# A change to a kernel

A Trainium2 kernel in raw Bass. Each change is traced through the code before it is run; then its result is given, and at the end why.

## The inputs

From the reference program:

~~~python
D_MODEL = 1024
BATCH = 1
SEQ = 256
DEPTH = 4
N_MIXERS = 3
BLOCK = 128
ROPE_THETA = 10000.0
NORM_EPS = 1e-6
A_HEADS = 8
A_HEAD_DIM = D_MODEL // (2 * A_HEADS)
A_V_DIM = 2 * A_HEAD_DIM
A_IN = 4 * A_HEADS * A_HEAD_DIM + A_HEADS * A_V_DIM
B_HEADS = 16
B_HEAD_DIM = D_MODEL // B_HEADS
B_IN = 3 * B_HEADS * B_HEAD_DIM
C_HEADS = 16
C_KV_HEADS = 2
C_GROUP = C_HEADS // C_KV_HEADS
C_HEAD_DIM = 64
WINDOW = 128
C_IN = (C_HEADS + 2 * C_KV_HEADS) * C_HEAD_DIM
ROPE_DIM = 64
FFN_HIDDEN = -(-8 * D_MODEL // (3 * 256)) * 256
N_A = (DEPTH + 2) // 3
N_B = (DEPTH + 1) // 3
N_C = DEPTH // 3
DEPTH_2 = 1
PLE_DIM = 256
HEAD_DIM = 64
ATTN_WIDTH = D_MODEL // 2
ATTN_HEADS = ATTN_WIDTH // HEAD_DIM
SSM_WIDTH = D_MODEL - ATTN_WIDTH
SSM_GROUP = 16
SSM_GROUPS = SSM_WIDTH // SSM_GROUP
SSM_STATE = 64
MIX_WIDTH = ATTN_WIDTH + SSM_WIDTH
IN_WIDTH = 4 * ATTN_WIDTH + 2 * SSM_WIDTH
DILATED_CONFIGS = ((128, 1), (512, 4), (2048, 16))
BLOCK_Q = 128
EPS = 1e-6
DT_MIN = 1e-3
def setup_inputs(seed=0):
    out = dict(first_inputs(seed))
    for name, value in second_inputs(seed + 1).items():
        if name != "x":
            out[name + "_2"] = value
    return out
def setup_inputs(seed=0):
    import zlib
    import numpy as np
    out = dict(_drawn_inputs(seed))
    spreads = {}
    factors = {'c_sinks': 3.933,
     'mix_norm_2': 8.0,
     'q_norm_2': 8.0,
     'k_norm_2': 8.0,
     'lambda_re_2': 64.0,
     'lambda_im_2': 64.0,
     'log_dt_2': 64.0,
     'b_re_2': 64.0,
     'b_im_2': 64.0,
     'c_re_2': 64.0,
     'c_im_2': 64.0,
     'w_glu_2': 4.431,
     'b_glu_2': 64.0,
     'ple_norm_2': 64.0,
     'p_2': 2.914,
     'w_ple_gate_2': 4.347,
     'w_ple_proj_2': 2.92}
    for name, (base, spread) in spreads.items():
        noise = np.random.default_rng([zlib.crc32(name.encode()), seed]).standard_normal(out[name].shape)
        drawn = base * np.exp(spread * noise) if base else spread * noise
        out[name] = __import__('jax').numpy.asarray(drawn.astype(out[name].dtype))
    for name, factor in factors.items():
        out[name] = (out[name] * factor).astype(out[name].dtype)
    return out
~~~

## The kernel

This version passes the check below. Parts that the changes do not touch are left out, as marked.

~~~python
import math
from contextlib import ExitStack
import numpy as np
import concourse.bass as bass
from concourse import mybir
F32 = mybir.dt.float32
F32R = mybir.dt.float32r
I32 = mybir.dt.int32
ALU = mybir.AluOpType
ACT = mybir.ActivationFunctionType
AX = mybir.AxisListType.X
P = 128
TOK = 256
M = TOK // P
D = 1024
KT = D // P
HALF = 32
HD = 64
FFN = 2816
FCH = 256
NCH = FFN // FCH
RING = 3
UNIT = 2048
# ... lines 24 to 34 left out
CONSTS = {}
# ... lines 36 to 56 left out
    at = 0
# ... lines 58 to 72 left out
LAYERS = ["diff", "stick", "window", "diff"]
D_ORDER = (0, 2, 1, 3, 4, 5)
D_GROUPS = (("q", 0), ("k", 0), ("q", 2), ("k", 2), ("q", 4), ("q", 6), ("k", 4), ("k", 6))
# ... lines 76 to 101 left out
    first, second = col_units(D)
# ... lines 103 to 107 left out
    for li, kind in enumerate(LAYERS):
# ... lines 109 to 112 left out
        for _ in range(NCH - 1):
# ... lines 114 to 119 left out
    return sum(len(c) for c in (col_units(MIXER[kind]["cols"]) if kind == "dilated" else in_chunks(kind)))
def build(nc, a, out, layers=DEPTH):
    ctx = ExitStack()
    with ctx:
# ... lines 124 to 128 left out
        w_head = sb("w_head", [P, RING, UNIT], F32R)
        w_rest = sb("w_rest", [P, RING, UNIT], F32R)
        x = sb("x", [P, M, D])
        tok = sb("tok", [P, M, D])
# ... lines 133 to 229 left out
        ps = ctx.enter_context(nc.psum_tensor("ps", [P, 8, 512], F32))
# ... lines 231 to 243 left out
        head_done = sem("head_done")
        rest_done = sem("rest_done")
        unit_used = sem("unit_used")
# ... lines 247 to 253 left out
        bank_ready = sem("bank_ready")
# ... lines 255 to 263 left out
        xt_ready = sem("xt_ready")
        xt_head_done = sem("xt_head_done")
        xt_rest_done = sem("xt_rest_done")
# ... lines 267 to 272 left out
        hidt_head = sem("hidt_head")
        hidt_rest = sem("hidt_rest")
# ... lines 275 to 310 left out
        wt_done = sem("wt_done")
# ... lines 312 to 332 left out
        layer_names = LAYERS[:layers]
# ... lines 334 to 354 left out
        def quarters(u):
            return 4 * u if u <= FIRST_RAW else 4 * (u - RAW_UNITS)
        TURNS = sum({"diff": 8, "stick": 8, "window": 5}[k] for k in layer_names) + 9
        GLU_AT = ((4, 0), (5, 0), (7, 0), (7, TOK))
        def glu_bank(j):
            bank, at = GLU_AT[j]
# ... lines 361 to 365 left out
        def pieces(u):
            row, k0, kt = WEIGHTS[u]
            if row is None:
                return [(slice(1024 * h, 1024 * h + 1024), None, 2) for h in range(2)]
            n = UNIT // kt
            return [(slice(n * t, n * t + n), gain_t[:, k0 + t, row:row + 1], 1 if n == 512 else t % 2) for t in range(kt)]
        def acc_bank(kind, m, c):
            return {"diff": 2 + 2 * m + c, "stick": 2 + m + 2 * c, "window": C_ACC[m, c]}[kind]
        def closing(kind, u):
            if kind == "ffn":
# ... lines 376 to 381 stand in the diff
            return (q_t if what == "q" else k_t)[:, first:first + 2, :]
# ... lines 383 to 386 left out
        def diff_o(t):
            bank, at = (t // 2, 256 * (t % 2)) if t < 4 else ((0, 256 * (t % 2)) if t < 6 else (1, 0) if t == 6 else (6, 0))
# ... lines 389 to 393 left out
        def win_o(t):
            at = 256 * (t % 2)
# ... lines 396 to 547 left out
            pool.tensor_copy(ident_r[:, :], C("ident"))
# ... lines 549 to 601 left out
        def _(act):
            n = dict(turn=0, xt=0, sq=0, bank=0, rstd=0, x=0, pair=0, o=0, oa=0, chain=0, ffn=0)
            scratch = []
            def square(src, accum, over=None):
                if scratch:
                    act.wait_ge(*scratch.pop())
                if over is None:
                    n["chain"] += 1
# ... lines 610 to 616 stand in the diff
                assert not raw_unit(u)
# ... lines 618 to 624 stand in the diff
                    if count:
                        ins.then_inc(head_done, count)
            def entry(by_half, split=None, norm=True, groups=range(4), there=None):
                for g in groups:
                    n["xt"] += 1
                    act.wait_ge(xt_ready, n["xt"])
                    act.activation(group(xt_head, g, by_half), group_bank(g, by_half), ACT.Copy).then_inc(xt_head_done, 1)
                    if g == 1 and split is not None:
                        head(split)
                if norm:
                    square_of_x(0, there)
                    square_of_x(1, there)
            def square_of_x(m, there=None):
                if n["x"]:
                    act.wait_ge(x_ready, n["x"] - 4 + (there or (2, 4))[m])
                else:
                    act.wait_ge(x_in[m], 16)
                n["sq"] += 1
                square(x[:, m, :], sq4[:, m, 0:1], (sq_done, n["sq"]))
            def squares_of(some):
                for m, c, bank, ready in some:
                    act.wait_ge(*(ready if isinstance(ready, tuple) else (bank_ready, n["bank"] + ready)))
                    n["sq"] += 1
                    square(ps[:, bank, :], sq4[:, m, c:c + 1], (sq_done, n["sq"]))
# ... lines 649 to 664 left out
            def window(u):
# ... lines 666 to 710 left out
                spread_out(6)
# ... lines 712 to 735 stand in the diff
                def chunk_out(j):
# ... lines 737 to 789 left out
                spread_out(7)
# ... lines 791 to 798 stand in the diff
                return close("diff", u)
            def stick(u):
# ... lines 801 to 857 left out
                head(u + 12 + RING)
# ... lines 859 to 868 stand in the diff
                    if bank:
# ... lines 870 to 873 left out
                def hidt(c, more=0):
                    act.wait_ge(hidt_ready, f + c + 1 + more)
                    act.activation(ht_head[:, :, :], ps[:, 6, :].rearrange("p (t c) -> p t c", t=2), ACT.Copy).then_inc(hidt_head, 1)
# ... lines 877 to 891 left out
                    hidt(2, i)
# ... lines 893 to 901 stand in the diff
                    head(u - 2 + RING)
                    these, banks = closing("ffn", u)
                    squares_of(these)
# ... lines 905 to 918 stand in the diff
                        act.wait_ge(*((in_half, j) if j and m == 0 else (unit_used, u + 2 * j + 2)))
                        act.activation(dst[:, m, :], ps[:, m, :], func, scale=rstd_x[:, m:m + 1]).then_inc(in_out, 1)
                def turned(dst, bank, by=1.0):
                    n["turn"] += 1
                    act.wait_ge(turn_ready, n["turn"])
                    act.activation(dst, ps[:, bank, :].rearrange("p (t c) -> p t c", t=2), ACT.Copy, scale=by).then_inc(turn_used, 1)
                def squares(i):
                    act.wait_ge(in_out, 2 * i + 4)
                    for m in range(M):
                        for h in range(8):
                            at = 16 * i + 8 * m + h
# ... lines 930 to 1046 left out
            for li, kind in enumerate(layer_names):
# ... lines 1048 to 1050 left out
                elif kind == "stick":
                    u = stick(u)
# ... lines 1053 to 1059 stand in the diff
            head(u + RING)
            act.preload_act_table_set("sigmoid_and_others")
            act.wait_ge(rstd_done, n["rstd"] + 1)
            for j, first in ((0, u + 2), (1, u + 4)):
                for m in range(M):
                    act.wait_ge(*((bank_ready, n["bank"] + 1) if (j, m) == (1, 0) else (unit_used, first)))
# ... lines 1066 to 1068 left out
        def _(dve):
            n = dict(chain=0, xt=0, sq=0, bank=0, add=0, rstd=0, pair=0, o=0, ffn=0, rope=0)
            def step(ins):
# ... lines 1072 to 1083 stand in the diff
                    if by is None:
                        ins = dve.tensor_tensor(w_rest[:, s, w], w_raw[:, s, w], hd, ALU.subtract)
                    else:
                        ins = dve.scalar_tensor_tensor(w_rest[:, s, w], w_raw[:, s, w], by, hd, ALU.mult, ALU.subtract)
                    if count:
                        ins.then_inc(rest_done, count)
            def xt_rest_of(g, by_half):
                n["xt"] += 1
                dve.wait_ge(xt_head_done, n["xt"])
                dve.tensor_tensor(group(xt_rest, g, by_half), group_bank(g, by_half), group(xt_head, g, by_half).bitcast(F32),
                                  ALU.subtract).then_inc(xt_rest_done, 1)
            def rsqrt(sums, width, count, rows=None):
                v, h, w, y, out_ = (t_[:, 0:width] for t_ in (rows or (ms, rs_h, rs_a, rs_b, rstd)))
# ... lines 1097 to 1120 left out
            def posted(part, squares, last=False):
                m, c, bank, _ = part
                dve.wait_ge(sq_done, squares)
                ins = dve.tensor_tensor(tok[:, m, cols_of(c)], ps[:, bank, :], gain[:, cols_of(c)], ALU.mult)
                if last:
                    ins.then_inc(raw_done, 1)
                return ins
# ... lines 1128 to 1130 left out
            def residual(kind, u, narrow=False):
                these, banks = closing(kind, u)
                at = {p_[0:2]: n["sq"] + 1 + i for i, p_ in enumerate(these)}
                part = {p_[0:2]: p_ for p_ in these}
                dve.wait_ge(gain_in, 16 * (n["add"] + 1))
                posted(part[0, 0], at[0, 0])
                mean_begun(0, at[0, 0])
                rsqrt_half(0, at[0, 1])
# ... lines 1139 to 1164 stand in the diff
                n["sq"] += 4
                if kind != "ffn":
# ... lines 1167 to 1186 left out
            def rope(dst, src, m, heads, added_elsewhere=None):
# ... lines 1188 to 1400 left out
            def window(u):
# ... lines 1402 to 1466 left out
                heads_out(4)
                sums(6)
                xt(2)
                sums(7)
                rest(u + 6 + RING)
                heads_out(6)
                xt(3)
                n["pair"] += 8
                n["o"] += 8
                residual("window", u + 9)
                return u + 9
            def diff(u, li, o_before):
                def chunk_out(j):
                    dve.wait_ge(unit_used, u + 2 * j + 2)
                    w = cols_of(D_ORDER[j])
                    for m in range(M):
                        if n["rope"] >= M:
                            dve.wait_ge(rope_added, n["rope"] - M + 1)
# ... lines 1485 to 1507 left out
                def heads_norm(some):
# ... lines 1509 to 1512 left out
                    for t in range(lo, hi):
                        for m in range(M):
                            at = 2 * (t - lo) + m
# ... lines 1516 to 1537 left out
                heads_norm((4, 7))
# ... lines 1539 to 1546 stand in the diff
                residual("diff", u)
                return u
            def stick(u):
# ... lines 1550 to 1566 left out
                for s in range(12):
# ... lines 1568 to 1581 left out
                    if s == 8:
# ... lines 1583 to 1590 stand in the diff
                f = n["ffn"] * NCH
                def hidden(c, more=0, bank=0):
                    dve.wait_ge(silu_done, f + c + 1 + more)
# ... lines 1594 to 1596 left out
                def hidt(c, more=0):
                    dve.wait_ge(hidt_head, f + c + 1 + more)
# ... lines 1599 to 1620 left out
                rest(v + 5 + RING)
# ... lines 1622 to 1631 stand in the diff
                return u + FFN_UNITS
            dve.wait_ge(gain_turned, 1)
            dve.tensor_copy(gain_t[:, :, 0:MIX_ROW], ps[:, 5, 0:KT * MIX_ROW].rearrange("p (k r) -> p k r", k=KT)).then_inc(gain_there, 1)
# ... lines 1635 to 1692 left out
        def _(pe):
            n = dict(xt=0, turn=0, ev_a=0, ev_v=0, rope=0, tok=0, x=0, o_a=0, o_v=0, pair=0, o=0, ffn=0)
            ident = C("ident")
            def product(out_, kmaj_tiles, t, m, s, off, width, first, last):
                hd, rt = (x_[:, t, P * m:P * m + P] for x_ in kmaj_tiles)
                wh, wr = w_head[:, s, off:off + width], w_rest[:, s, off:off + width]
# ... lines 1699 to 1707 stand in the diff
                        pe.wait_ge(xt_rest_done, n["xt"] - 1)
                    if by_half:
                        blocks = [(4 * (g % 2) + t, g // 2) for t in range(4)]
                    else:
                        blocks = [(2 * g + t, m) for t in range(2) for m in range(M)]
                    for i, (k, m) in enumerate(blocks):
                        last = pe.transpose(ps[:, 6 + g % 2, P * i:P * i + P], (x if by_half else tok)[:, m, P * k:P * k + P], ident)
                    last.then_inc(xt_ready, 1)
# ... lines 1716 to 1728 stand in the diff
                    unit = u + second * half
# ... lines 1730 to 1737 stand in the diff
                    if g == 3 or g == (2 if by_half else 1):
                        last.then_inc(unit_used, 1)
                base = n["xt"]
                transposes(0)
                transposes(1)
                products(0)
# ... lines 1744 to 1754 stand in the diff
                    tiles = [(t, m) for t in range(kt) for m in range(M)]
                    if k0:
                        tiles.sort(key=lambda tm: tm[1])
                    for t, m in tiles:
                        if m == 0:
                            pe.wait_ge(rest_done, quarters(u) + t + 1)
# ... lines 1761 to 1766 left out
            def xs():
                n["x"] += 4
                return [(x_ready, n["x"] - 3 + g) for g in range(4)]
# ... lines 1770 to 1775 left out
            def late_rows_turned():
# ... lines 1777 to 1780 left out
                pe.transpose(ps[:, 5, KT * R:KT * R + PAR], s5_rows, ident[0:PAR, 0:PAR]).then_inc(late_turned, 1)
            def s5_weights_turned(i):
                pe.wait_ge(wide_done, 1)
                for r_ in range(2):
# ... lines 1785 to 1791 stand in the diff
                i_ = MAP * MASKS.index("dilated")
                def half_unit(s, m):
# ... lines 1794 to 1796 left out
                    for t in range(4):
                        pe.wait_ge(rest_done, 4 * (u + s) + t + 1)
# ... lines 1799 to 1998 left out
            def diff(u):
# ... lines 2000 to 2064 left out
                def tok_turned(g):
                    if g == 0:
                        pe.wait_ge(t_done, pair + 7)
                    elif g == 2:
                        pe.wait_ge(e_done, pair + 8)
                    pe.wait_ge(tok_ready, tok_ + (1, 1, 2, 3)[g])
                    for t in range(2):
                        for m in range(M):
                            k = 2 * g + t
                            last = pe.transpose(ps[:, D_XT[g], TOK * t + P * m:TOK * t + P * m + P], tok[:, m, P * k:P * k + P], ident)
                    last.then_inc(xt_ready, 1)
                def out_tile(unit_, c, t, m):
                    return product(ps[:, 2 + 2 * m + c, :], XT, t, m, unit_ % RING, 512 * (t % 4), 512, t == 0, t == KT - 1)
                def out_products(unit_, c, k, m):
                    out_tile(unit_, c, k, m)
                    return out_tile(unit_, c, k + 1, m)
# ... lines 2081 to 2105 left out
                pe.wait_ge(rest_done, 4 * (u + 14))
# ... lines 2107 to 2109 left out
                for k in (0, 2):
                    last = out_products(u + 13, 1, k, 1)
                last.then_inc(unit_used, 1)
# ... lines 2113 to 2130 stand in the diff
                tr, pair, o_, o_v, xt, ev_v = (n[k] for k in ("turn", "pair", "o", "o_v", "xt", "ev_v"))
                i_ = MAP * MASKS.index("window")
                mask = masks_r[:, i_:i_ + MAP]
                def half_unit(s, m):
                    if s >= 2 and m == 0:
                        pe.wait_ge(evac_v, ev_v + s - 1)
# ... lines 2137 to 2142 left out
                def turn_group(i):
                    pe.wait_ge(evac_v, ev_v + i + 1)
                    if i == 4:
                        pe.wait_ge(xt_rest_done, xt + 1)
                    elif i:
                        pe.wait_ge(turn_used, tr + i)
                    for t in range(2):
                        for m in range(M):
                            c = 1280 + P * t if i == 0 else 256 * (i - 1) + P * t
# ... lines 2152 to 2157 stand in the diff
                    half = [slice(HD * c, HD * c + HD) for c in range(2)]
                    for c in range(2):
# ... lines 2160 to 2187 left out
                def tok_turned(g):
                    pe.wait_ge(o_done_v, o_v + 2 * g + 2)
                    if g == 0:
                        pe.wait_ge(turn_used, tr + 4)
                    elif g == 3:
                        pe.wait_ge(t_done, pair + 8)
                    for t in range(2):
                        for m in range(M):
                            k = 2 * g + t
                            last = pe.transpose(ps[:, C_XT[g], TOK * t + P * m:TOK * t + P * m + P], tok[:, m, P * k:P * k + P], ident)
                    last.then_inc(xt_ready, 1)
                def out_tile(unit_, c, t, m):
                    return product(ps[:, acc_bank("window", m, c), :], XT, t, m, unit_ % RING, 512 * (t % 4), 512, t == 0, t == KT - 1)
                def out_products(unit_, c, k, m):
                    out_tile(unit_, c, k, m)
                    return out_tile(unit_, c, k + 1, m)
# ... lines 2204 to 2243 left out
                pe.wait_ge(rest_done, 4 * (u + 8))
                pe.wait_ge(xt_rest_done, xt + 3)
                out_products(u + 7, 0, 4, 0)
                out_tile(u + 7, 0, 4, 1)
                values(6)
# ... lines 2249 to 2263 stand in the diff
                tr, xt, ev_v, ev_a = (n[k] for k in ("turn", "xt", "ev_v", "ev_a"))
                out_of = [(evac_v, ev_v + 1), (evac_a, ev_a + 1), (evac_v, ev_v + 2), (evac_a, ev_a + 2), (evac_a, ev_a + 3), (evac_v, ev_v + 3)]
# ... lines 2266 to 2276 left out
                def turn_group(i):
                    what, first = D_GROUPS[i]
# ... lines 2279 to 2316 left out
                def tok_turned(g):
                    pe.wait_ge(o_taken, (1, 2, 3, 5)[g])
                    if g == 2:
                        pe.wait_ge(stick_e, 8)
                    for t in range(2):
                        for m in range(M):
                            k = 2 * g + t
                            last = pe.transpose(ps[:, B_XT[g], TOK * t + P * m:TOK * t + P * m + P], tok[:, m, P * k:P * k + P], ident)
                    last.then_inc(xt_ready, 1)
                def out_tile(unit_, c, t, m):
                    return product(ps[:, acc_bank("stick", m, c), :], XT, t, m, unit_ % RING, 512 * (t % 4), 512, t == 0, t == KT - 1)
                def out_products(unit_, c, k, m):
                    out_tile(unit_, c, k, m)
                    return out_tile(unit_, c, k + 1, m)
# ... lines 2331 to 2361 left out
                for k in (0, 2):
                    last = out_products(u + 13, 1, k, 1)
                last.then_inc(unit_used, 1)
# ... lines 2365 to 2382 stand in the diff
                f = n["ffn"] * NCH
                def gate_up(u, more=0, bank=0, between=lambda: None):
                    for half in range(2):
                        for t in range(4):
                            pe.wait_ge(rest_done, 4 * (u + half) + t + 1 + more * 4 * RING)
# ... lines 2388 to 2393 left out
                def turn_hidden(c, more=0):
                    pe.wait_ge(hid_done, f + c + 1 + more)
                    for t in range(2):
                        for m in range(M):
                            last = pe.transpose(ps[:, 6, TOK * t + P * m:TOK * t + P * m + P], hid[:, m, P * t:P * t + P], ident)
                    last.then_inc(hidt_ready, 1)
                def down_product(u, t, m, j, of=HT, first=False, last_=False):
                    return product(ps[:, 2 + 2 * m + j, :], of, t, m, u % RING, 1024 * t + 512 * j, 512, first and t == 0, last_ and t == 1)
                def down(u, c, more=0, first=False):
# ... lines 2403 to 2406 left out
                    for t, m, j in tiles:
                        if first and (t, m, j) == (0, 1, 0):
                            pe.wait_ge(hid_done, f + 2)
                        if (m, j) == (0, 0):
# ... lines 2411 to 2417 stand in the diff
                        pe.wait_ge(rest_done, 4 * u + 2 * t + 2)
                        for j in range(2):
                            down_product(u, t, 0, j)
                    turn_hidden(NCH - 1)
# ... lines 2422 to 2436 stand in the diff
                    down_product(v, 1, 1, 1, LAST_HT, last_=True).then_inc(unit_used, 1)
                gate_up(u + 2, bank=4, between=lambda: turn_hidden(0))
                down(u + 4, 0, first=True)
                turn_hidden(1)
                with pe.Fori(0, NCH - 3) as i:
                    gate_up(u + 5, i)
                    down(u + 7, 1, i)
# ... lines 2444 to 2461 stand in the diff
                if kind == "diff":
                    u = diff(u)
                elif kind == "stick":
# ... lines 2465 to 2473 stand in the diff
            u = last_gate(u + 2)
# ... lines 2475 to 2492 left out
~~~

## The check

Each version is built for the chip and then run in the instruction-level simulator with its race detector on. The run must end, and the outputs must be finite and agree with the reference within bounds. A version can fail by a data race, a semaphore race, a deadlock, NaN or inf, wrong values, a read of memory that it has not written, or a refusal by the build. The simulator fills memory that was never written with NaN and refuses most reads of bytes that still belong to an earlier tile. The race detector takes semaphore waits and drains, with what follows from them, as order. Queue order serves between TensorE's matmuls and transposes, except in the row-tile case below; on another engine it does not order a compute instruction's write after an earlier compute instruction's read, whatever the distance. It also counts as data races, when nothing orders them, two engines on one PSUM bank and 32-partition quadrant, reads included; two matmuls from different row tiles of one tiling mode into one bank and quadrant; and two Pool instructions in which different Q7 cores both read or both write the same 16 partitions, the cores being counted from each operand's start partition. A wait on an engine's compute instruction covers its earlier compute instructions. Most reads of SBUF or PSUM bytes last written under another tensor's name are refused, padding included.

## Change 1, to the kernel above

~~~diff
--- before.py
+++ after.py
@@ -376,6 +376,9 @@
                 return [(0, 0, 2, 1), (0, 1, 3, 2), (1, 0, 4, 3), (1, 1, 5, (unit_used, u))], 3
             ready = {(0, 0): 1, (0, 1): 2, (1, 0): (unit_used, u - 1), (1, 1): (unit_used, u)}
             return [(m, c, acc_bank(kind, m, c), ready[m, c]) for m in range(M) for c in range(2)], 2
+        def quarters_of(u, some):
+            all_ = pieces(u)
+            return all_[some[0] * len(all_) // 4:some[1] * len(all_) // 4], sum(c for _, _, c in all_[:some[0] * len(all_) // 4])
         LAST_HT = (xt_head[:, 6:8, :], xt_rest[:, 6:8, :])
         def diff_turned(i):
             what, first = D_GROUPS[i]
@@ -610,7 +613,7 @@
                     over = (a_step, n["chain"])
                 act.activation(scr_a[:, 0:src.shape[-1]], src, ACT.Square, accum_out=accum).then_inc(over[0], 1)
                 scratch.append(over)
-            def head(u, more=0, between=None):
+            def head(u, more=0, between=None, some=(0, 4)):
                 if isinstance(more, int) and more == 0 and u >= TOTAL:
                     return
                 s = u % RING
@@ -618,7 +621,7 @@
                 act.wait_ge(raw_in[s], 32 * (u // RING + 1) + more * 32)
                 if u >= RING:
                     act.wait_ge(unit_used, u - RING + 1 + more * RING)
-                for i, (w, by, count) in enumerate(pieces(u)):
+                for i, (w, by, count) in enumerate(quarters_of(u, some)[0]):
                     if between and i == 1:
                         between()
                     ins = act.activation(w_head[:, s, w], w_raw[:, s, w], ACT.Copy, scale=1.0 if by is None else by)
@@ -712,24 +715,33 @@
                 exp(7)
                 xt(2)
                 spread_out(7)
-                head(u + 6 + RING)
+                head(u + 6 + RING, some=(0, 3))
                 xt(3)
+                head(u + 6 + RING, some=(3, 4))
                 n["pair"] += 8
                 n["o"] += 8
                 return close("window", u + 9)
-            def close(kind, u, between=None):
+            def close(kind, u):
                 these, banks = closing(kind, u)
-                squares_of(these)
+                squares_of(these[0:2])
+                if kind == "ffn":
+                    head(u - 2 + RING, some=(0, 2))
+                    squares_of(these[2:3])
+                else:
+                    squares_of(these[2:3])
+                    head(u - 2 + RING, some=(0, 2))
                 n["bank"] += banks
                 n["x"] += 4
-                if between:
-                    between()
                 entry(True, norm=False, groups=(0, 1))
-                head(u - 2 + RING)
+                head(u - 2 + RING, some=(2, 3))
+                squares_of(these[3:4])
+                head(u - 2 + RING, some=(3, 4))
                 square_of_x(0)
+                head(u - 1 + RING, some=(0, 2))
                 entry(True, norm=False, groups=(2,))
-                head(u - 1 + RING)
+                head(u - 1 + RING, some=(2, 3))
                 entry(True, norm=False, groups=(3,))
+                head(u - 1 + RING, some=(3, 4))
                 square_of_x(1)
                 return u
             def diff(u, first):
@@ -791,8 +803,9 @@
                 xt(2)
                 head(u + 12 + RING)
                 head_squares(7)
-                head(u + 13 + RING)
+                head(u + 13 + RING, some=(0, 3))
                 xt(3)
+                head(u + 13 + RING, some=(3, 4))
                 u += 16
                 n["pair"] += 8
                 n["o"] += 8
@@ -859,10 +872,11 @@
                 one_taken(6)
                 xt(2)
                 one_taken(7)
-                head(u + 13 + RING)
+                head(u + 13 + RING, some=(0, 3))
                 xt(3)
+                head(u + 13 + RING, some=(3, 4))
                 return close("stick", u + 16)
-            def ffn(u, narrow=False, between=None):
+            def ffn(u, narrow=False):
                 f = n["ffn"] * NCH
                 def silu(u, more=0, bank=0):
                     act.wait_ge(unit_used, u + more * 3)
@@ -893,9 +907,10 @@
                 v = u + 3 * (NCH - 3)
                 head(v + 5 + RING)
                 silu(v + 7)
-                head(v + 6 + RING)
+                head(v + 6 + RING, some=(0, 2))
                 act.wait_ge(hidt_ready, f + NCH)
                 act.activation(LAST_HT[0], ps[:, 6, :].rearrange("p (t c) -> p t c", t=2), ACT.Copy).then_inc(hidt_head, 1)
+                head(v + 6 + RING, some=(2, 4))
                 n["ffn"] += 1
                 u += FFN_UNITS
                 if narrow:
@@ -905,14 +920,20 @@
                     n["bank"] += banks
                     n["x"] += 4
                     s5_weights_there(0)
-                    entry(True, u - 1 + RING)
+                    entry(True, norm=False, groups=(0, 1))
+                    head(u - 1 + RING)
+                    entry(True, norm=False, groups=(2,))
+                    s5_weights_there(2)
+                    entry(True, norm=False, groups=(3,))
+                    square_of_x(0)
+                    square_of_x(1)
                     return u
-                return close("ffn", u, between)
+                return close("ffn", u)
             def s5_weights_there(i):
                 dst = (b_t, c_t)[i // 2]
                 for r_ in range(2):
                     act.wait_ge(wt_ready, i + r_ + 1)
-                    act.activation(dst[:, r_, :, :].rearrange("p k c -> p (k c)"), ps[:, 6 + r_, :], ACT.Copy).then_inc(wt_done, 1)
+                    act.activation(dst[:, r_, :, :].rearrange("p k c -> p (k c)"), ps[:, (6, 2)[i // 2] + r_, :], ACT.Copy).then_inc(wt_done, 1)
             def dilated(u):
                 def out_of(j, dst, func):
                     for m in range(M):
@@ -1053,7 +1074,7 @@
                 else:
                     u = window(u)
                 n["rstd"] += 1
-                u = ffn(u, layer_names[li + 1:li + 2] == ["window"], (lambda: s5_weights_there(2)) if li == 2 else None)
+                u = ffn(u, layer_names[li + 1:li + 2] == ["window"])
             n["rstd"] += 1
             u = dilated(u)
             entry(True, u - 1 + RING, there=(3, 4))
@@ -1072,12 +1093,12 @@
                 ins.then_inc(v_step, 1)
                 n["chain"] += 1
                 dve.wait_ge(v_step, n["chain"])
-            def rest(u, more=0):
+            def rest(u, more=0, some=(0, 4)):
                 if isinstance(more, int) and more == 0 and u >= TOTAL:
                     return
                 s = u % RING
-                there = 0
-                for w, by, count in pieces(u):
+                these, there = quarters_of(u, some)
+                for w, by, count in these:
                     there += count
                     dve.wait_ge(head_done, quarters(u) + there + (0 if count else 1) + more * 4 * RING)
                     hd = w_head[:, s, w].bitcast(F32)
@@ -1139,26 +1160,23 @@
                 entered(0, 0)
                 step(posted(part[0, 1], at[0, 1]))
                 entered(0, 1)
-                if narrow:
-                    posted(part[1, 0], at[1, 0])
-                    xt_rest_of(0, True)
-                    xt_rest_of(1, True)
-                else:
-                    xt_rest_of(0, True)
-                    posted(part[1, 0], at[1, 0])
+                posted(part[1, 0], at[1, 0])
+                xt_rest_of(0, True)
+                xt_rest_of(1, True)
                 mean_begun(1, at[1, 0])
+                if not narrow:
+                    rest(u - 2 + RING, some=(0, 1))
                 rsqrt_half(1, at[1, 1])
                 entered(1, 0)
-                if not narrow:
-                    xt_rest_of(1, True)
-                    rest(u - 2 + RING)
-                    xt_rest_of(2, True)
                 posted(part[1, 1], at[1, 1], True)
                 dve.wait_ge(raw_done, n["add"] + 1)
                 entered(1, 1)
                 if narrow:
                     xt_rest_of(2, True)
                     rest(u - 1 + RING)
+                else:
+                    rest(u - 2 + RING, some=(1, 4))
+                    xt_rest_of(2, True)
                 xt_rest_of(3, True)
                 n["bank"] += banks
                 n["add"] += 1
@@ -1539,8 +1557,9 @@
                 xt(2)
                 rest(u + 12 + RING)
                 heads_norm((7, 8))
-                rest(u + 13 + RING)
+                rest(u + 13 + RING, some=(0, 3))
                 xt(3)
+                rest(u + 13 + RING, some=(3, 4))
                 u += 16
                 n["pair"] += 8
                 n["o"] += 8
@@ -1583,8 +1602,9 @@
                         s5_coefficient()
                 rest(u + 12 + RING)
                 xt(2)
-                rest(u + 13 + RING)
+                rest(u + 13 + RING, some=(0, 3))
                 xt(3)
+                rest(u + 13 + RING, some=(3, 4))
                 residual("stick", u + 16)
                 return u + 16
             def ffn(u, widen=False):
@@ -1622,10 +1642,11 @@
                 if widen:
                     c_widened()
                 hidden(NCH - 1)
-                rest(v + 6 + RING)
+                rest(v + 6 + RING, some=(0, 2))
                 dve.wait_ge(hidt_head, f + NCH)
                 dve.tensor_tensor(LAST_HT[1], ps[:, 6, :].rearrange("p (t c) -> p t c", t=2), LAST_HT[0].bitcast(F32), ALU.subtract)\
                    .then_inc(hidt_rest, 1)
+                rest(v + 6 + RING, some=(2, 4))
                 if widen:
                     rest(v + 7 + RING)
                 n["ffn"] += 1
@@ -1699,9 +1720,83 @@
                 pe.matmul(out_, hd, wh, start=first, stop=False)
                 pe.matmul(out_, hd, wr, start=False, stop=False)
                 return pe.matmul(out_, rt, wh, start=False, stop=last)
+            def by_heads(out_, kmaj_tiles, t, m, s, off, width, first=False):
+                return pe.matmul(out_, kmaj_tiles[0][:, t, P * m:P * m + P], w_head[:, s, off:off + width], start=first, stop=False)
+            def by_w_rest(out_, kmaj_tiles, t, m, s, off, width, last=False):
+                return pe.matmul(out_, kmaj_tiles[0][:, t, P * m:P * m + P], w_rest[:, s, off:off + width], start=False, stop=last)
+            def by_x_rest(out_, kmaj_tiles, t, m, s, off, width, last=False):
+                return pe.matmul(out_, kmaj_tiles[1][:, t, P * m:P * m + P], w_head[:, s, off:off + width], start=False, stop=last)
             XT = (xt_head, xt_rest)
             HT = (ht_head, ht_rest)
-            def entry(u, waits, by_half, second=1, between=lambda: None, narrow=False, late=False):
+            entering = {}
+            def turn_x(g):
+                pe.wait_ge(*entering["x"][g])
+                pe.wait_ge(xt_rest_done, n["xt"] - 1)
+                for t in range(4):
+                    k, m = 4 * (g % 2) + t, g // 2
+                    last = pe.transpose(ps[:, 6 + g % 2, P * t:P * t + P], x[:, m, P * k:P * k + P], ident)
+                last.then_inc(xt_ready, 1)
+                n["xt"] += 1
+            def first_half_turned():
+                entering["x"], entering["base"] = xs(), n["xt"]
+                turn_x(0)
+                turn_x(1)
+            def late_entry(u):
+                base = entering["base"]
+                def heads(g):
+                    half, m = g % 2, g // 2
+                    pe.wait_ge(xt_head_done, base + g + 1)
+                    for t in range(4):
+                        pe.wait_ge(head_done, quarters(u + half) + t + 1)
+                        by_heads(ps[:, m, :], XT, 4 * half + t, m, (u + half) % RING, 512 * t, 512, half + t == 0)
+                def w_rests(g, last=False):
+                    half, m = g % 2, g // 2
+                    for t in range(4):
+                        pe.wait_ge(rest_done, quarters(u + half) + t + 1)
+                        by_w_rest(ps[:, m, :], XT, 4 * half + t, m, (u + half) % RING, 512 * t, 512, last and t == 3)
+                def x_rests(g, last=False):
+                    half, m = g % 2, g // 2
+                    pe.wait_ge(xt_rest_done, base + g + 1)
+                    for t in range(4):
+                        ins = by_x_rest(ps[:, m, :], XT, 4 * half + t, m, (u + half) % RING, 512 * t, 512, last and t == 3)
+                    return ins
+                heads(0)
+                w_rests(0)
+                heads(1)
+                x_rests(0)
+                turn_x(2)
+                x_rests(1)
+                turn_x(3)
+                heads(2)
+                w_rests(2)
+                heads(3)
+                w_rests(1, True)
+                w_rests(3)
+                x_rests(2).then_inc(unit_used, 1)
+                x_rests(3, True).then_inc(unit_used, 1)
+            def closing_products(kind, u, xt, second, after_turns):
+                def bank(m, c):
+                    return ps[:, acc_bank(kind, m, c), :]
+                pe.wait_ge(xt_head_done, xt + 4)
+                for c in range(2):
+                    for k in (6, 7):
+                        by_heads(bank(0, c), XT, k, 0, (u + c) % RING, 512 * (k % 4), 512)
+                for c in range(2):
+                    for k in (6, 7):
+                        by_w_rest(bank(0, c), XT, k, 0, (u + c) % RING, 512 * (k % 4), 512)
+                    pe.wait_ge(xt_rest_done, xt + 4)
+                    for k in (6, 7):
+                        last = by_x_rest(bank(0, c), XT, k, 0, (u + c) % RING, 512 * (k % 4), 512, k == 7)
+                    last.then_inc(bank_ready, 1)
+                for c in range(2):
+                    for k in range(second[c], KT):
+                        if c == 1 and k == KT - after_turns:
+                            first_half_turned()
+                        last = product(bank(1, c), XT, k, 1, (u + c) % RING, 512 * (k % 4), 512, k == 0, k == KT - 1)
+                    last.then_inc(unit_used, 1)
+                if not after_turns:
+                    first_half_turned()
+            def entry(u, waits, by_half, second=1, between=lambda: None, narrow=False):
                 def transposes(g):
                     pe.wait_ge(*waits[g])
                     if n["xt"] >= 2:
@@ -1716,13 +1811,20 @@
                     n["xt"] += 1
                 def narrow_products(g):
                     half, m = g % 2, g // 2
+                    four_ = range(4 * half, 4 * half + 4)
+                    pe.wait_ge(xt_head_done, base + g + 1)
+                    for k in four_:
+                        pe.wait_ge(head_done, 4 * u + k // 2 + 1)
+                        by_heads(ps[:, 0, 256 * m:256 * m + 256], XT, k, m, u % RING, 256 * k, 256, k == 0)
+                    for k in four_:
+                        pe.wait_ge(rest_done, 4 * u + k // 2 + 1)
+                        by_w_rest(ps[:, 0, 256 * m:256 * m + 256], XT, k, m, u % RING, 256 * k, 256)
                     pe.wait_ge(xt_rest_done, base + g + 1)
-                    for k in range(4 * half, 4 * half + 4):
-                        pe.wait_ge(rest_done, 4 * u + k // 2 + 1)
-                        last = product(ps[:, 0, 256 * m:256 * m + 256], XT, k, m, u % RING, 256 * k, 256, k == 0, k == KT - 1)
+                    for k in four_:
+                        last = by_x_rest(ps[:, 0, 256 * m:256 * m + 256], XT, k, m, u % RING, 256 * k, 256, k == KT - 1)
                     if g == 3:
                         last.then_inc(unit_used, 1)
-                def products(g, amid=None):
+                def products(g):
                     if narrow:
                         return narrow_products(g)
                     half = g % 2 if by_half else g // 2
@@ -1730,8 +1832,6 @@
                     pe.wait_ge(xt_rest_done, base + g + 1)
                     for t in range(4) if by_half else (2 * (g % 2), 2 * (g % 2) + 1):
                         pe.wait_ge(rest_done, quarters(unit) + t + 1)
-                        if amid and t == 2:
-                            amid()
                         for m in (g // 2,) if by_half else range(M):
                             last = product(ps[:, m, :], XT, 4 * half + t, m, unit % RING, 512 * t, 512,
                                            half + t == 0, half == 1 and t == 3)
@@ -1744,11 +1844,8 @@
                 between()
                 transposes(2)
                 products(1)
-                if late:
-                    products(2, lambda: transposes(3))
-                else:
-                    transposes(3)
-                    products(2)
+                transposes(3)
+                products(2)
                 products(3)
             def last_gate(u):
                 for c, width, k0, kt in col_units(D)[1]:
@@ -1785,7 +1882,7 @@
                     for k in range(4):
                         src = b_wide[:, r_, 4 * k:4 * k + 4, :, :].rearrange("p i g c -> p (i g c)") if i == 0 else \
                             c_wide[:, r_, k, :, :].rearrange("p g n -> p (g n)")
-                        last = pe.transpose(ps[:, 6 + r_, P * k:P * k + P], src, ident)
+                        last = pe.transpose(ps[:, (6, 2)[i // 2] + r_, P * k:P * k + P], src, ident)
                     last.then_inc(wt_ready, 1)
             def dilated(u):
                 tr, pair, tok_ = (n[k] for k in ("turn", "pair", "tok"))
@@ -2113,18 +2210,12 @@
                 pe.wait_ge(rest_done, 4 * (u + 15))
                 pe.wait_ge(xt_rest_done, xt + 3)
                 out_products(u + 14, 0, 4, 0)
+                tok_turned(3)
                 pe.wait_ge(rest_done, 4 * (u + 16))
                 out_products(u + 15, 1, 4, 0)
-                tok_turned(3)
-                out_products(u + 14, 0, 4, 1)
-                out_tile(u + 15, 1, 4, 1)
-                pe.wait_ge(xt_rest_done, xt + 4)
-                out_products(u + 14, 0, 6, 0).then_inc(bank_ready, 1)
-                out_products(u + 15, 1, 6, 0).then_inc(bank_ready, 1)
-                out_tile(u + 15, 1, 5, 1)
-                out_products(u + 14, 0, 6, 1).then_inc(unit_used, 1)
-                out_products(u + 15, 1, 6, 1).then_inc(unit_used, 1)
-                for k, by in (("turn", 8), ("pair", 8), ("xt", 4), ("tok", 3), ("rope", 8), ("ev_a", 2), ("o", 8), ("o_a", 8)):
+                n["xt"] += 4
+                closing_products("diff", u + 14, xt, (4, 4), 2)
+                for k, by in (("turn", 8), ("pair", 8), ("tok", 3), ("rope", 8), ("ev_a", 2), ("o", 8), ("o_a", 8)):
                     n[k] += by
                 return u + 16
             def window(u):
@@ -2152,6 +2243,8 @@
                             last = pe.transpose(ps[:, 6, TOK * t + P * m:TOK * t + P * m + P], qkv[:, m, c:c + P], ident)
                     last.then_inc(turn_ready, 1)
                 def scores(t):
+                    if t == 0:
+                        pe.wait_ge(wt_done, 4)
                     pe.wait_ge(turn_used, tr + t // 2 + 2)
                     if t >= 2:
                         pe.wait_ge(t_done, pair + t - 1)
@@ -2249,15 +2342,12 @@
                 values(7)
                 pe.wait_ge(rest_done, 4 * (u + 9))
                 out_products(u + 8, 1, 4, 0)
+                out_tile(u + 7, 0, 5, 1)
                 tok_turned(3)
-                out_tile(u + 7, 0, 5, 1)
-                out_products(u + 8, 1, 4, 1)
-                pe.wait_ge(xt_rest_done, xt + 4)
-                out_products(u + 7, 0, 6, 0).then_inc(bank_ready, 1)
-                out_products(u + 8, 1, 6, 0).then_inc(bank_ready, 1)
-                out_products(u + 7, 0, 6, 1).then_inc(unit_used, 1)
-                out_products(u + 8, 1, 6, 1).then_inc(unit_used, 1)
-                for k, by in (("turn", 5), ("pair", 8), ("o", 8), ("o_v", 8), ("xt", 4), ("ev_v", 5)):
+                out_tile(u + 8, 1, 4, 1)
+                n["xt"] += 4
+                closing_products("window", u + 7, xt, (6, 5), 0)
+                for k, by in (("turn", 5), ("pair", 8), ("o", 8), ("o_v", 8), ("ev_v", 5)):
                     n[k] += by
                 return u + 9
             def stick(u):
@@ -2365,18 +2455,12 @@
                 pe.wait_ge(rest_done, 4 * (u + 15))
                 pe.wait_ge(xt_rest_done, xt + 3)
                 out_products(u + 14, 0, 4, 0)
+                tok_turned(3)
                 pe.wait_ge(rest_done, 4 * (u + 16))
                 out_products(u + 15, 1, 4, 0)
-                tok_turned(3)
-                out_products(u + 14, 0, 4, 1)
-                out_tile(u + 15, 1, 4, 1)
-                pe.wait_ge(xt_rest_done, xt + 4)
-                out_products(u + 14, 0, 6, 0).then_inc(bank_ready, 1)
-                out_products(u + 15, 1, 6, 0).then_inc(bank_ready, 1)
-                out_tile(u + 15, 1, 5, 1)
-                out_products(u + 14, 0, 6, 1).then_inc(unit_used, 1)
-                out_products(u + 15, 1, 6, 1).then_inc(unit_used, 1)
-                for k, by in (("turn", 8), ("xt", 4), ("ev_v", 3), ("ev_a", 3)):
+                n["xt"] += 4
+                closing_products("stick", u + 14, xt, (4, 4), 2)
+                for k, by in (("turn", 8), ("ev_v", 3), ("ev_a", 3)):
                     n[k] += by
                 return u + 16
             def ffn(u, narrow=False):
@@ -2411,7 +2495,39 @@
                             pe.wait_ge(rest_done, 4 * u + 2 * t + 2 + more * 4 * RING)
                         last = down_product(u, t, m, j, first=first)
                     last.then_inc(unit_used, 1)
-                def two_last(u, narrow):
+                def two_last(u):
+                    v = u + 1
+                    pe.wait_ge(hidt_rest, f + NCH - 1)
+                    for t in range(2):
+                        pe.wait_ge(rest_done, 4 * u + 2 * t + 2)
+                        down_product(u, t, 0, 0)
+                        if t:
+                            turn_hidden(NCH - 1)
+                        down_product(u, t, 0, 1)
+                    pe.wait_ge(hidt_head, f + NCH)
+                    pe.wait_ge(head_done, 4 * v + 4)
+                    for j in range(2):
+                        for t in range(2):
+                            by_heads(ps[:, 2 + j, :], LAST_HT, t, 0, v % RING, 1024 * t + 512 * j, 512)
+                    pe.wait_ge(rest_done, 4 * v + 4)
+                    for j in range(2):
+                        for t in range(2):
+                            by_w_rest(ps[:, 2 + j, :], LAST_HT, t, 0, v % RING, 1024 * t + 512 * j, 512)
+                        pe.wait_ge(hidt_rest, f + NCH)
+                        for t in range(2):
+                            last = by_x_rest(ps[:, 2 + j, :], LAST_HT, t, 0, v % RING, 1024 * t + 512 * j, 512, t == 1)
+                        last.then_inc(bank_ready, 1)
+                    for j in range(2):
+                        for t in range(2):
+                            last = down_product(u, t, 1, j)
+                    last.then_inc(unit_used, 1)
+                    for j in range(2):
+                        if j:
+                            first_half_turned()
+                        for t in range(2):
+                            last = down_product(v, t, 1, j, LAST_HT, last_=True)
+                        last.then_inc(unit_used if j else bank_ready, 1)
+                def two_last_narrow(u):
                     v = u + 1
                     pe.wait_ge(hidt_rest, f + NCH - 1)
                     for t in range(2):
@@ -2422,15 +2538,12 @@
                     down_product(u, 0, 1, 0)
                     down_product(u, 1, 1, 0)
                     down_product(u, 0, 1, 1)
-                    if narrow:
-                        down_product(u, 1, 1, 1).then_inc(unit_used, 1)
+                    down_product(u, 1, 1, 1).then_inc(unit_used, 1)
                     pe.wait_ge(hidt_rest, f + NCH)
                     pe.wait_ge(rest_done, 4 * v + 4)
                     for j in range(2):
                         down_product(v, 0, 0, j, LAST_HT)
                         down_product(v, 1, 0, j, LAST_HT, last_=True).then_inc(bank_ready, 1)
-                    if not narrow:
-                        down_product(u, 1, 1, 1).then_inc(unit_used, 1)
                     down_product(v, 0, 1, 0, LAST_HT)
                     down_product(v, 1, 1, 0, LAST_HT, last_=True).then_inc(bank_ready, 1)
                     down_product(v, 0, 1, 1, LAST_HT)
@@ -2444,18 +2557,22 @@
                     turn_hidden(2, i)
                 u += 2 + 3 * (NCH - 2)
                 gate_up(u)
-                two_last(u + 2, narrow)
+                if narrow:
+                    two_last_narrow(u + 2)
+                else:
+                    two_last(u + 2)
                 n["ffn"] += 1
                 return u + 4
             pe.wait_ge(ident_in, 16)
             u = 0
             for li, kind in enumerate(layer_names):
                 m_ = MIXER[kind]
-                if li in (2, 3):
-                    s5_weights_turned(2 * li - 4)
-                    pe.wait_ge(wt_done, 2 * li - 2)
-                if li:
-                    entry(u, xs(), True, narrow=kind == "window", late=kind != "window")
+                if kind == "window":
+                    s5_weights_turned(0)
+                    pe.wait_ge(wt_done, 2)
+                    entry(u, xs(), True, between=lambda: s5_weights_turned(2), narrow=True)
+                elif li:
+                    late_entry(u)
                 else:
                     gains_turned()
                     entry(u, [(x_in[0], 16)] * 2 + [(x_in[1], 16)] * 2, True, between=late_rows_turned)
@@ -2465,9 +2582,9 @@
                     u = stick(u)
                 else:
                     u = window(u)
-                entry(u, xs(), True, late=True)
+                late_entry(u)
                 u = ffn(u, layer_names[li + 1:li + 2] == ["window"])
-            entry(u, xs(), True, late=True)
+            late_entry(u)
             u = dilated(u)
             waits = xs()
             entry(u, [waits[0], waits[2], waits[2], waits[3]], True)
~~~

### Trace

1. The hunks, in order.
- `quarters_of(u, some)`: slices `pieces(u)` and returns the count that precedes the slice.
- ACT `head(..., some)`: part of a unit in `w_head`, `head_done`.
- ACT window tail: `head(u + 6 + RING)` split (0,3) / `xt(3)` / (3,4).
- ACT `close`: squares, heads and entry groups interleaved (`sq_done`, `head_done`, `xt_head_done`).
- ACT diff and stick tails: unit u+16 split around `xt(3)`.
- ACT ffn: last head split around the `LAST_HT` copy. The narrow end is reordered and `s5_weights_there` i=2 uses banks 2,3.
- DVE `rest(..., some)`; `residual` reordered; diff, stick and ffn rests split. No hunk touches DVE `window`.
- PE: `by_heads`, `by_w_rest`, `by_x_rest`, `turn_x`, `first_half_turned`, `late_entry`, `closing_products` (banks 0, 1, 6, 7 and the accumulators).
- PE `entry` narrow form split, `late` removed; s5 turning i=2 moved to banks 2,3; a `wt_done` 4 wait in window `scores(0)`.
- PE diff, window and stick tails call `closing_products`; `two_last` is rewritten and `two_last_narrow` kept.
- PE main loop: `late_entry` replaces the wide entries that had `late` true.

2. Slices. Four pieces with count 1: (0,3) gives pieces 0..2, (3,4) gives piece 3 with preceding count 3. Eight pieces with counts 0,1,...: (0,1) gives two pieces, and (1,4) starts with count 1. Two pieces of count 2: (0,3) gives index 0:1, (3,4) gives 1:2, (2,3) is empty, (0,1) is empty and (1,4) is both. The union is always complete and `there` starts right: `sum(c for _, _, c in all_[:...])`. No piece is lost or repeated.

3. Diff tail, old u. ACT does quarters 0..2 of unit u+16, then `xt(3)`, then quarter 3. DVE does `rest(u + 13 + RING, some=(0, 3))`, `xt(3)`, then `some=(3, 4)`. Could DVE wait on quarter 3 before group 3? It asks only for `head_done` quarters+3 first, so no. Stick has the same pair on both engines. Both close.

4. PE closing, diff. The old remainder was m=0: k 6,7 for both c; m=1: k 4..7 for both c. `closing_products("diff", u + 14, xt, (4, 4), 2)` does exactly that. At c=1, k=6 it calls `first_half_turned`. Does that x turn overwrite operands still needed? Entry groups 0,1 fill tiles 0..7 of token half m=0, while the remaining products read m=1. `x_ready` 1,2 need squares of (0,0) and (0,1), gated by the two `bank_ready` increments already issued. ACT's third square needs `(unit_used, u - 1)`, incremented at the end of c=0. So the turn does not wait for its own later products.

5. `turn_x(g)` waits for `xt_rest_done` n["xt"]-1. With base b this is b-1, b, b+1, b+2 for g=0..3, the rest of the group two earlier. `n["xt"] += 4` precedes `closing_products`, so base already counts the mixer groups.

6. `late_entry`: bank 0 opens in `heads(0)` with start at half+t==0 and stops in `w_rests(1, True)`, after `x_rests(1)`. Bank 1 opens in `heads(2)` and stops in `x_rests(3, True)`. `heads(1)` needs unit u+1 heads: `close` issues its last quarter after `squares_of(these[3:4])`, gated by `unit_used` u, which PE gives before `late_entry`. `turn_x(3)` needs `x_ready` 4; DVE reaches `entered(1, 1)` before `rest(u - 2 + RING, some=(1, 4))`. `w_rests(1)` comes after that turn. No cycle here.

7. `two_last`: m=0 increments `bank_ready` twice, then (1,0) gets the third after `unit_used` for unit u. ACT's `head(u - 2 + RING, some=(0, 2))` needs that `unit_used`, issued ahead. `first_half_turned` follows `bank_ready` 3, and bank 6 was freed by `hidt_rest` f+NCH. Closes.

8. Window tail, ACT. New order: `xt(2)`, `spread_out(7)`, `head(u + 6 + RING, some=(0, 3))`, `xt(3)`, `head(u + 6 + RING, some=(3, 4))`. The unit is u+9. Its fourth quarter is issued only once ACT has passed `xt(3)`, which needs the fourth `xt_ready` of this mixer.

9. Window tail, DVE, unchanged: `sums(7)`, `rest(u + 6 + RING)`, `heads_out(6)`, `xt(3)`. With the default `some=(0, 4)` it walks all pieces of unit u+9. The last one executes `dve.wait_ge(head_done, quarters(u) + there + ...)`, so for four pieces the value is quarters(u+9)+4. Only ACT's (3,4) part supplies the fourth. A two-piece unit would likewise have its second piece after `xt(3)`.

10. Can PE release `xt(3)` without DVE going on? `tok_turned(3)` begins with `pe.wait_ge(o_done_v, o_v + 2 * g + 2)`, that is o_v+8, before the transposes and `last.then_inc(xt_ready, 1)`. The body of `heads_out` is left out. The printed counts place it: DVE calls `heads_out(4)` before `xt(2)`, whose PE side needs o_v+6, and `heads_out(6)` before `xt(3)`, whose PE side needs o_v+8; the window mixer adds 8 to `o_v`. Heads 6 and 7 therefore come from `heads_out(6)`, which stands behind the blocked `rest`.

11. Cycle: DVE `rest` of u+9 waits for ACT's quarter 3; ACT waits in `xt(3)` for PE's `xt_ready`; PE waits for `o_done_v` o_v+8; DVE must pass `rest` to reach `heads_out(6)`. The Trainium skill's PSUM page calls the ScalarE and VectorE queues strict FIFO, so neither gets past its blocked wait. Before the change ACT issued all of `head(u + 6 + RING)` before `xt(3)`, so DVE could proceed.

12. Is the window layer reached? `LAYERS` has it at index 2. Its narrow entry: products read `4 * u + k // 2 + 1`, quarters matched by two pieces each. The s5 turning i=2 writes banks 2,3 through `between`, while ACT copies between groups 2 and 3. PE's group 3 transposes and products do not wait on `wt_done` 4, which is asked for only in `scores(0)`. No earlier stop appears.

13. Ranking: the three-engine cycle in the window mixer is certain on every schedule, given that `heads_out(6)` makes the last `o_done_v` increments. Other reorderings traced (late entries, closings, `two_last`) close. The forecast is a deadlock at layer 2, from a split made on ACT and not on DVE in the window tail.

Verdict before the run: it deadlocks (chance of passing: 5 in 100).

### Result

The version deadlocked.

~~~text
DeadlockException: Deadlock detected!
simulate(): machine quiescent with 10 timeline(s) still parked — deadlock:
  Core 0: DVE waits for ACT, ACT waits for PE, PE waits for DVE.
  The program has branches, so an instruction said to be still to come may never run.
  Core 0: DVE is stuck at I-4420 (TensorScalarPtr, kernel.py:1108): head_done (Sem112) is 431 and must be >= 432. ACT I-2028 (Activation, kernel.py:627) would add 1, but comes 2 instructions after I-2025, where ACT is stuck; 200 more instructions would add to it.
  Core 0: ACT is stuck at I-2025 (Activation, kernel.py:687): xt_ready (Sem132) is 31 and must be >= 32. PE I-8837 (Matmult, kernel.py:2290) would add 1, but comes 4 instructions after I-8833, where PE is stuck; 24 more instructions would add to it.
  Core 0: PE is stuck at I-8833 (EventSemaphore, just before kernel.py:2290): o_done_v (Sem156) is 6 and must be >= 8. DVE I-4422 (TensorTensor, kernel.py:1416) would add 1, but comes 1 instruction after I-4420, where DVE is stuck; 5 more instructions would add to it.
  Core 0: SP is stuck at I-11513 (FusedRegOps, just before kernel.py:436): rest_done (Sem113) is 431 and must be >= 432. DVE I-4420 (TensorScala
~~~

## Trying a fix

Steps 8 to 11 found this cycle. DVE at `head_done` 431 of 432 is the whole `rest(u + 6 + RING)`, ACT at `xt_ready` 31 of 32 is `xt(3)`, PE at `o_done_v` 6 of 8 awaits `heads_out(6)`. DVE needs ACT's split too.

~~~diff
--- before.py
+++ after.py
@@ -1487,7 +1487,8 @@
                 xt(2)
                 sums(7)
-                rest(u + 6 + RING)
+                rest(u + 6 + RING, some=(0, 3))
                 heads_out(6)
                 xt(3)
+                rest(u + 6 + RING, some=(3, 4))
                 n["pair"] += 8
                 n["o"] += 8
~~~

DVE now asks only for what ACT issues before `xt(3)`, so `heads_out(6)` runs and PE can turn group 3. The slices (0, 3) and (3, 4) cover the unit once, and its `rest_done` total is unchanged. The remaining risk is a fault hidden behind the stop: the window closing and its late entry reuse banks whose `C_ACC` is not printed, and layer 3 and the last block have not run. Chance of passing: 77 in 100.

The patched version passed the check.

The pass confirms that the split `rest` ends the stop and that the window closing, its late entry and all that follows hold in the simulator; the patched version was not run on a chip. It cures the fault and keeps ACT's split. It gives up issuing the last quarter's `rest` ahead of `heads_out(6)` and `xt(3)`. `diff` and `stick` already split both engines alike, so no other tail needs mending.

## Why change 1 failed

The deciding rule is from the code and the message: each engine's program stops at an unmet wait, and the skill's PSUM page calls the ScalarE and VectorE queues strict FIFO. Before the change, ACT issued the whole `head(u + 6 + RING)` ahead of its `xt(3)`, so DVE's whole `rest` could finish and reach `heads_out(6)`. A chip would hang on the same three waits; not run.

The trace in hindsight. The forecast of a deadlock was right, and steps 9 to 11 decided it.

Step 10 inferred from counts that `heads_out(6)` makes the last `o_done_v` increments, its body being left out; the message bears this out with DVE I-4422, which would add 1, just behind the stuck I-4420. Step 12's question whether the window layer is reached is settled by the stop at its tail, and the closing orders traced in steps 4 to 7 ran to the end in the patched version.

Step 5 holds in its values: `turn_x(g)` waits for `xt_rest_done` b+g-1, and group g's own rest brings the count to b+g+1, so the wait is for the rest of the group two earlier at every g.

To carry over. When a producer's piece of work is moved behind a wait on one engine, check every consumer of that piece on the other engines: a consumer left ahead of the increments that this wait depends on closes a cycle.
